# A change to a kernel

A Trainium2 kernel in Tile. Each change is traced through the code before it is run; then its result is given, and at the end why.

## The inputs

From the reference program:

~~~python
D_MODEL = 1024
BATCH = 1
SEQ = 2048
DEPTH = 1
HEAD_DIM = 64
MIX_WIDTH = D_MODEL
FOX_HEADS = (MIX_WIDTH // 2) // HEAD_DIM
SWA_Q_HEADS = (MIX_WIDTH // 2) // HEAD_DIM
SWA_KV_HEADS = 2
SWA_GROUP = SWA_Q_HEADS // SWA_KV_HEADS
WINDOW = 128
Q_BLOCK = 128
ROPE_THETA = 10000.0
RMS_EPS = 1e-6
FOX_W = FOX_HEADS * HEAD_DIM
SWA_W = SWA_Q_HEADS * HEAD_DIM
SWA_KV_W = SWA_KV_HEADS * HEAD_DIM
IN_SIZES = (FOX_W, FOX_W, FOX_W, FOX_HEADS, FOX_W, SWA_W, SWA_KV_W, SWA_KV_W, SWA_W)
IN_WIDTH = FOX_W * 4 + FOX_HEADS + SWA_W * 2 + SWA_KV_W * 2
kernel_name = "hybrid_fox_swa_sink_parallel_heads"
_drawn_inputs = setup_inputs
def setup_inputs(seed: int = 0) -> dict:
    key = jax.random.key(seed)
    ks = jax.random.split(key, 12)
    x = jax.random.normal(ks[0], (BATCH, SEQ, D_MODEL), jnp.float32)
    c = jax.random.normal(ks[1], (BATCH, D_MODEL), jnp.float32)
    positions = jnp.broadcast_to(jnp.arange(SEQ, dtype=jnp.int32)[None, :], (BATCH, SEQ))
    w_ada = jax.random.normal(ks[2], (DEPTH, D_MODEL, 3 * D_MODEL), jnp.float32) * (0.5 * D_MODEL ** -0.5)
    b_ada = jax.random.normal(ks[3], (DEPTH, 3 * D_MODEL), jnp.float32) * 0.02
    g_pre = 1.0 + 0.1 * jax.random.normal(ks[4], (DEPTH, D_MODEL), jnp.float32)
    w_in = jax.random.normal(ks[5], (DEPTH, D_MODEL, IN_WIDTH), jnp.float32) * D_MODEL ** -0.5
    b_fgate = jax.random.uniform(ks[6], (DEPTH, FOX_HEADS), jnp.float32, 1.0, 4.0)
    sinks = jax.random.normal(ks[7], (DEPTH, SWA_Q_HEADS), jnp.float32)
    w_out = jax.random.normal(ks[8], (DEPTH, MIX_WIDTH, D_MODEL), jnp.float32) * MIX_WIDTH ** -0.5
    g_post = 1.0 + 0.1 * jax.random.normal(ks[9], (DEPTH, D_MODEL), jnp.float32)
    return {"x": x, "c": c, "positions": positions, "w_ada": w_ada, "b_ada": b_ada,
            "g_pre": g_pre, "w_in": w_in, "b_fgate": b_fgate, "sinks": sinks,
            "w_out": w_out, "g_post": g_post}
def setup_inputs(seed=0):
    import zlib
    import numpy as np
    out = dict(_drawn_inputs(seed))
    spreads = {}
    factors = {'sinks': 8.0}
    for name, (base, spread) in spreads.items():
        noise = np.random.default_rng([zlib.crc32(name.encode()), seed]).standard_normal(out[name].shape)
        drawn = base * np.exp(spread * noise) if base else spread * noise
        out[name] = __import__('jax').numpy.asarray(drawn.astype(out[name].dtype))
    for name, factor in factors.items():
        out[name] = (out[name] * factor).astype(out[name].dtype)
    return out
~~~

## The kernel

This version passes the check below. Parts that the changes do not touch are left out, as marked.

~~~python
import math
from contextlib import ExitStack
import concourse.bass as bass
import concourse.tile as tile
from concourse import mybir
from concourse.bass_isa import ReduceOp
from concourse.masks import make_identity
from concourse._compat import with_exitstack
F32 = mybir.dt.float32
F32R = mybir.dt.float32r
F16 = mybir.dt.float16
BF16 = mybir.dt.bfloat16
I32 = mybir.dt.int32
AF = mybir.ActivationFunctionType
ALU = mybir.AluOpType
AX = mybir.AxisListType
P = 128
S = 2048
D = 1024
KT = D // P
NB = S // P
CH = 512
NCH = S // CH
HALF = 1024
EPS = 1e-6
PS_SCALE = 2.0 ** -25
NEG = -1.0e30
VB = P + 8
LIFT = 10.0 * math.log(2.0)
LIFT_A = 3.0 * math.log(2.0)
XA, XB, XC = 2.0 ** 15, 2.0 ** 6, 2.0 ** -5
XM, XR, VW = 66, 69, 129
TWO_PI = 2.0 * math.pi
OFF_QA, OFF_KA, OFF_VA, OFF_FA, OFF_ZA = 0, 512, 1024, 1536, 1544
OFF_QB, OFF_KB, OFF_VB, OFF_ZB = 2056, 2568, 2696, 2824
# ... lines 36 to 52 left out
):
    nc = tc.nc
    V, A, G, PE, SP = nc.vector, nc.scalar, nc.gpsimd, nc.tensor, nc.sync
    xs, os_ = x[0], out[0]
    w_ada0, w_in0, w_out0 = w_ada[0], w_in[0], w_out[0]
    DRAM = bass.MemoryType.DRAM
    PSUM = bass.MemoryType.PSUM
    dram = ctx.enter_context(tc.tile_pool(name="dram", bufs=1, space=DRAM))
    bkx = ExitStack()
    ps_bk = bkx.enter_context(tc.tile_pool(name="ps_bk", bufs=1, space=PSUM, reuse_waits="tile"))
    psx = ExitStack()
    ps_x = psx.enter_context(tc.tile_pool(name="ps_x", bufs=5, space=PSUM, reuse_waits="tile"))
    const = ctx.enter_context(tc.tile_pool(name="const", bufs=1))
    small = ctx.enter_context(tc.tile_pool(name="small", bufs=4))
    o_d = [dram.tile([CH, D], F32, name=f"o_d{t}") for t in range(NCH)]
    z_d = dram.tile([KT, P, S], F32, name="z_d")
    cs_d = dram.tile([32, S], F32, name="cs_d")
    sn_d = dram.tile([2, 32, S], F32, name="sn_d")
    mx_d = [dram.tile([P, 1], F32, name=f"mx_d{n}") for n in range(3)]
    gg_d = dram.tile([P, D], F32, name="gg_d")
    def sm(n, tag):
        return small.tile([P, n], F32, tag=tag, name=tag)
    def pow2_floor(dst, src, bits_tag):
        t = sm(1, bits_tag)
        V.tensor_scalar(t[:], src, 1.0e-30, None, op0=ALU.max)
        V.tensor_scalar(dst.bitcast(I32), t[:].bitcast(I32), 0x7F800000, None, op0=ALU.bitwise_and)
    def rsqrt_mean(dst, ss, n):
        v = sm(n, "rs_v")
        V.tensor_scalar(v[:], ss, 1.0 / D, EPS, op0=ALU.mult, op1=ALU.add)
        y = sm(n, "rs_y")
        h = small.tile([P, n], I32, tag="rs_h", name="rs_h")
        V.tensor_scalar(h[:], v[:].bitcast(I32), 1, None, op0=ALU.logical_shift_right)
        V.tensor_scalar(y[:].bitcast(I32), h[:], -1, 0x5F3759DF, op0=ALU.mult, op1=ALU.add)
        for it in range(3):
            t = sm(n, "rs_t")
            V.tensor_tensor(t[:], y[:], y[:], op=ALU.mult)
            V.tensor_tensor(t[:], t[:], v[:], op=ALU.mult)
            V.tensor_scalar(t[:], t[:], -0.5, 1.5, op0=ALU.mult, op1=ALU.add)
            y2 = dst if it == 2 else sm(n, "rs_y")
            V.tensor_tensor(y2[:], y[:], t[:], op=ALU.mult)
            y = y2
    right = ExitStack()
    hpool = right.enter_context(tc.tile_pool(name="hpool", bufs=1, side="right"))
    wpool = right.enter_context(tc.tile_pool(name="wpool", bufs=2, side="right"))
    wpq = right.enter_context(tc.tile_pool(name="wpq", bufs=1, side="right"))
    mxp = right.enter_context(tc.tile_pool(name="mxp", bufs=3, side="right"))
    early = ExitStack()
    def early_pool(name, bufs):
        return early.enter_context(tc.tile_pool(name=name, bufs=bufs, side="right", reuse_waits="tile"))
    xin, hst, vbw = early_pool("xin", 5), early_pool("hst", 3), early_pool("vbw", 1)
    swx = ExitStack()
    swc = swx.enter_context(tc.tile_pool(name="swc", bufs=1))
    hT = [hpool.tile([P, 2, KT, CH], F16, name=f"hT{i}") for i in range(NCH)]
    cosT = swc.tile([P, S], F32, name="cosT")
    sinT = swc.tile([P, S], F32, name="sinT")
    pH = const.tile([P, 1], F32, name="pH")
    Gp = const.tile([P, KT], F32, name="Gp")
    Shp = const.tile([P, KT], F32, name="Shp")
    ident = const.tile([P, P], F32, name="ident")
    identb = const.tile([P, P], BF16, name="identb")
    identh = const.tile([P, P], F16, name="identh")
    dmaskT = const.tile([P, P], BF16, name="dmaskT")
    lift = const.tile([P, 1], F32, name="lift")
    pfl = const.tile([P, 1], F32, name="pfl")
    csum = const.tile([P, 8, NB], F32, name="csum")
    dmask = const.tile([P, P], BF16, name="dmask")
    triu = const.tile([P, P], F32, name="triu")
    ones = const.tile([P, P], F32, name="ones")
    sil = const.tile([P, KT], F32, name="sil")
    kf = const.tile([P, 1], F32, name="kf")
    bmask = const.tile([P, 2 * P], F32, name="bmask")
    bfg = const.tile([P, 8], F32, name="bfg")
    snk = const.tile([P, 8], F32, name="snk")
    def kappa(pw, name):
        kap = const.tile([P, 1], F32, name=f"kap_{name}")
        V.tensor_scalar(kap[:], pw[:], pH[:], 0.125, op0=ALU.mult, op1=ALU.mult)
        return kap
    bk = [ps_bk.tile([P, CH], F32, name=f"bk{n}") for n in range(3)]
    held, order_ = set(), [0, 1, 2]
    def bank(hold=False):
        n = next(n for n in order_ if n not in held)
        order_.remove(n)
        order_.append(n)
        if hold:
            held.add(n)
        return n
    def release(n):
        held.discard(n)
        order_.remove(n)
        order_.append(n)
    late = []
    def after(n, f):
        late.append([n, f])
    def tick():
        now = [f for n, f in late if n <= 1]
        late[:] = [[n - 1, f] for n, f in late if n > 1]
        for f in now:
            f()
    wq = {}
    kaps_seen = []
    def w_load(key, pieces):
        width = VB if key == "vb" else P
        raw = (vbw if key == "vb" else wpool).tile([P, KT, width], F32, tag="wraw", name=f"wr_{key}")
        o = 0
        for col0, n in pieces:
            G.dma_start(raw[:, :, o:o + n], w_in0[:, col0:col0 + n].rearrange("(k p) n -> p k n", p=P))
            o += n
        wq[key] = [raw]
    def w_max(key):
        mx = sm(1, "w_mx")
        V.tensor_reduce(mx[:], wq[key][0][:], axis=AX.XY, op=ALU.max, apply_absolute_value=True)
        md = mx_d[len(kaps_seen) % 3]
        kaps_seen.append(key)
        G.dma_start(md[:], mx[:])
        wq[key].append(md)
    def w_back(key):
        mxr = mxp.tile([P, P], F32, tag="mxr", name="mxr")
        G.dma_start(mxr[:], wq[key].pop().rearrange("p o -> (p o)").partition_broadcast(P))
        wq[key].append(mxr)
    def w_split(key, floor):
        raw, mxr = wq[key]
# ... lines 174 to 184 left out
        whl = pool.tile([P, 2, KT, width], F16, tag="whl", name=f"wh_{key}")
# ... lines 186 to 189 left out
    scl, isc, czs, facs, kaps = {}, {}, {}, {}, {}
    def col(name):
        return const.tile([P, 1], F32, name=name)
# ... lines 193 to 214 left out
    def pieces(key):
        kind, j = key[:2], int(key[2:] or 0)
        if kind == "vb":
            return [(OFF_VB, P), (OFF_FA, 8)]
        if kind == "qk":
            return [(OFF_QA + j * 64, 64), (OFF_KA + j * 64, 64)]
        return [({"qb": OFF_QB, "kb": OFF_KB, "va": OFF_VA, "za": OFF_ZA, "zb": OFF_ZB}[kind] + j * P, P)]
    def proj_units(key, ci, evac):
        st_ = {}
        def unit(k):
            if k == 0:
                st_[0] = bank(True)
            whl, ps = wq[key], bk[st_[0]][:]
            for n, (a, b) in enumerate(((0, 0), (0, 1), (1, 0))):
                PE.matmul(ps, whl[:, a, k, :], hT[ci][:, b, k, :],
                          start=(k == 0 and n == 0), stop=(k == KT - 1 and n == 2))
            if k == KT - 1:
                evac(ps, lambda: release(st_[0]))
        return [lambda k=k: unit(k) for k in range(KT)]
    def value_units(key, ci, dst):
        st_ = {}
        def unit(n_):
            if n_ == 0:
                st_[0] = bank(True)
# ... lines 239 to 248 left out
                def low():
                    for h in range(2):
                        V.scalar_tensor_tensor(lo[:, :, h], pv4[:, :, h], PS_SCALE, hi[:, :, h],
                                               op0=ALU.mult, op1=ALU.subtract)
                    release(st_[0])
                after(2, low)
        return [lambda n=n: unit(n) for n in range(8)]
    def evac_z(kt, key, ci):
        def evac(ps, free):
            t = op_.tile([P, CH], F32, tag="tz", name="tz")
            def mul():
                V.scalar_tensor_tensor(t[:], t[:], 1.0, ps, op0=ALU.add, op1=ALU.mult)
                free()
                G.dma_start(z_d[kt, :, ci * CH:(ci + 1) * CH], t[:])
            after(1, lambda: A.activation(t[:], ps, AF.Tanh, scale=czs[key][:]))
            after(2, mul)
        return evac
    xt, rstd = {}, {}
    def load_x(t):
        xt[t] = xin.tile([P, D], F32, tag="xt", name=f"xt{t}")
        SP.dma_start(xt[t][:], xs[t * P:(t + 1) * P, :])
    def squares(ci):
        rstd[ci] = sm(4, "ss"), sm(4, "rst")
        for u in range(4):
            junk = hst.tile([P, D], BF16, tag="junk", name="junk", bufs=1)
            A.activation(junk[:], xt[ci * 4 + u][:], AF.Square, accum_out=rstd[ci][0][:, u:u + 1])
    def normal(ci):
        ss, rst = rstd.pop(ci)
        rsqrt_mean(rst, ss[:], 4)
        for u in range(4):
            t = ci * 4 + u
            V.tensor_scalar(xt[t][:], xt[t][:], rst[:, u:u + 1], None, op0=ALU.mult)
    def turn_x(ci, k):
        px = ps_x.tile([P, CH], F32, tag="x", name="px")
        for u in range(4):
            PE.transpose(px[:, u * P:(u + 1) * P], xt[ci * 4 + u][:, k * P:(k + 1) * P], ident[:])
        hf = hst.tile([P, CH], F32, tag="hf", name="hf")
        def split():
            V.tensor_copy(hT[ci][:, 0, k, :], hf[:])
            V.tensor_tensor(hT[ci][:, 1, k, :], hf[:], hT[ci][:, 0, k, :], op=ALU.subtract)
        after(1, lambda: A.activation(hf[:], px[:], AF.Identity, scale=Gp[:, k:k + 1], bias=Shp[:, k:k + 1]))
        after(2, split)
    start = ExitStack()
    st = start.enter_context(tc.tile_pool(name="start", bufs=1, reuse_waits="tile"))
    wad = start.enter_context(tc.tile_pool(name="wad", bufs=8, reuse_waits="tile"))
    with tc.manual_schedule():
        rows = st.tile([P, P], F32, name="rows")
        posi = st.tile([P, CH], I32, name="posi")
        ifr = st.tile([P, 1], F32, name="ifr")
# ... lines 298 to 304 left out
        def load_ada(half, k):
            wa[half, k] = wad.tile([P, D], F32, tag="wa", name=f"wa{half}{k}")
            SP.dma_start(wa[half, k][:], w_ada0[k * P:(k + 1) * P, half * D:(half + 1) * D])
# ... lines 308 to 322 left out
        cols = st.tile([P, 40], F32, name="cols")
        V.tensor_copy(cols[:], bk[0][:, :40])
        th = st.tile([P, KT], F32, name="th")
        A.activation(th[:], cols[:, 0:8], AF.Tanh, scale=0.5)
        hc = st.tile([P, KT], F32, name="hc")
# ... lines 328 to 338 left out
        zero = st.tile([P, 2 * P], F32, name="zero")
        V.memset(zero[:], 0.0)
        bm1 = st.tile([P, 2 * P], F32, name="bm1")
        G.affine_select(bm1[:], zero[:], [[-1, 2 * P]], ALU.is_ge, NEG, base=P, channel_multiplier=1)
        G.affine_select(bmask[:], bm1[:], [[1, 2 * P]], ALU.is_ge, NEG, base=-1, channel_multiplier=-1)
        dm32 = st.tile([P, P], F32, name="dm32")
        G.affine_select(dm32[:], zero[:, :P], [[-1, P]], ALU.is_ge, NEG, base=0, channel_multiplier=1)
        dm32t = st.tile([P, P], F32, name="dm32t")
        G.affine_select(dm32t[:], zero[:, :P], [[1, P]], ALU.is_ge, NEG, base=0, channel_multiplier=-1)
        G.affine_select(triu[:], ones[:], [[1, P]], ALU.is_ge, 0.0, base=0, channel_multiplier=-1)
        ang = st.tile([P, CH], F32, name="ang")
        kh = st.tile([P, CH], F32, name="kh")
        kl = st.tile([P, CH], F32, name="kl")
        V.tensor_copy(ang[:], posi[:])
        V.tensor_scalar(ang[:], ang[:], ifr[:], None, op0=ALU.mult)
        MAGIC = 1.5 * 2.0 ** 23
# ... lines 355 to 360 left out
        for _ in range(3):
# ... lines 362 to 369 left out
        PI_IN = 3.1415925
        V.tensor_scalar(ang[:], ang[:], PI_IN, -PI_IN, op0=ALU.min, op1=ALU.max)
        sp_ = st.tile([P, CH], F32, name="sp_")
        sn_ = st.tile([P, CH], F32, name="sn_")
        cs_ = st.tile([P, CH], F32, name="cs_")
# ... lines 375 to 389 left out
        acc = st.tile([P, D], F32, name="acc")
# ... lines 391 to 404 left out
        def col8(name):
            return st.tile([P, KT], F32, name=name)
# ... lines 407 to 418 left out
        bmx = st.tile([P, 1], F32, name="bmx")
        V.tensor_reduce(bmx[:], bnd[:], axis=AX.X, op=ALU.max)
        PE.transpose(bk[0][0:1, 0:P], bmx[:], ident[:])
        bm = st.tile([1, 1], F32, name="bm")
# ... lines 423 to 425 left out
        ipH = st.tile([P, 1], F32, name="ipH")
# ... lines 427 to 444 left out
    def open_fox():
        early.close()
        fxv = right.enter_context(tc.tile_pool(name="fxv", bufs=1, side="right", reuse_waits="tile"))
        vt = fx["vt"] = fxv.tile([P, NB, 8, VW], F16, name="vt")
        lk = fx["lk"] = fxv.tile([P, NB, XR], F16, name="lk")
        fx["lq"] = [fxv.tile([P, 4, XR], F16, name=f"lq{n}") for n in range(2)]
# ... lines 451 to 457 left out
    def va_units(j, ci):
        rows_ = slice(4 * ci, 4 * ci + 4)
        heads = slice(2 * j, 2 * j + 2)
        return value_units(f"va{j}", ci, lambda: (fx["vt"][:, rows_, heads, 0:64], fx["vt"][:, rows_, heads, 65:VW]))
    swa = ExitStack()
    def swa_pool(name, bufs, **kw):
        return swa.enter_context(tc.tile_pool(name=name, bufs=bufs, reuse_waits="tile", **kw))
    op_ = swa_pool("op", 3)
    onp = swa_pool("onp", 4)
    stp = swa_pool("stp", 2)
# ... lines 468 to 473 left out
    fl = fap.tile([P, NB, 8], F32, name="fl")
    kst = [kvp.tile([P, 2, S], F16, name=f"kst{g}") for g in range(2)]
    vb = kvp.tile([P, NB, 2, P], F16, name="vb")
    def evac_rope(ci, finish, pool):
        cols_ = slice(ci * CH, (ci + 1) * CH)
        def evac(ps, free):
            qf = swt.tile([P, CH], F32, tag="qf", name="qf")
            qs = swt.tile([P, CH], F32, tag="qs", name="qs")
            qc = op_.tile([P, CH], F32, tag="tz", name="qc")
            stg = pool.tile([P, 2, CH], F16, tag="st", name="stb")
            def copy():
                A.activation(qf[:], ps, AF.Copy, scale=PS_SCALE)
                for r in range(4):
                    SP.dma_start(qs[32 * r:32 * r + 32, :], qf[32 * (r ^ 1):32 * (r ^ 1) + 32, :])
            def cos():
                V.scalar_tensor_tensor(qc[:], ps, PS_SCALE, cosT[:, cols_], op0=ALU.mult, op1=ALU.mult)
                free()
            def low():
                V.tensor_tensor(stg[:, 1, :], qc[:], stg[:, 0, :], op=ALU.subtract)
                finish(stg)
            after(1, copy)
            after(2, cos)
            after(5, lambda: G.tensor_tensor(qs[:], qs[:], sinT[:, cols_], op=ALU.mult))
            after(6, lambda: V.tensor_tensor(qc[:], qc[:], qs[:], op=ALU.add))
            after(7, lambda: A.activation(stg[:, 0, :], qc[:], AF.Copy))
            after(8, low)
        return evac
    def kb_units(ci):
        cols_ = slice(ci * CH, (ci + 1) * CH)
        def finish(stg):
            for g in range(2):
                for h in range(2):
                    SP.dma_start(kst[g][64 * h:64 * h + 64, :, cols_], stg[64 * g:64 * g + 64, :, :])
        return proj_units("kb", ci, evac_rope(ci, finish, stp))
    def vb_units(ci):
        st_ = {}
        def unit(n_):
            u = n_ // 2
            if n_ % 4 == 0:
# ... lines 513 to 522 left out
                def high():
                    for h in range(2):
                        A.activation(vb[:, t0:t0 + 2, h, 0:64], ps2[:, :, 64 * h:64 * h + 64], AF.Copy, scale=PS_SCALE)
                def low():
                    for h in range(2):
                        V.scalar_tensor_tensor(vb[:, t0:t0 + 2, h, 64:128], ps2[:, :, 64 * h:64 * h + 64], PS_SCALE,
                                               vb[:, t0:t0 + 2, h, 0:64], op0=ALU.mult, op1=ALU.subtract)
                    V.scalar_tensor_tensor(fl[:, t0:t0 + 2, :], ps2[:, :, P:VB], kf[:],
                                           bfg[:].unsqueeze(1).broadcast_to([P, 2, 8]), op0=ALU.mult, op1=ALU.add)
                    release(n)
# ... lines 533 to 535 left out
    def gates():
        nf = fap.tile([P, NB, 8], F32, name="nf")
        V.tensor_scalar(nf[:], fl[:], -1.0, None, op0=ALU.mult)
        na = fap.tile([P, NB, 8], F32, name="na")
        V.tensor_tensor(na[:], fl[:], nf[:], op=ALU.min)
        def logs():
            A.activation(na[:], na[:], AF.Exp)
            A.activation(na[:], na[:], AF.Ln, bias=1.0)
        def sums():
# ... lines 545 to 549 left out
            cm = fap.tile([P, 2, NB, 8], F32, name="cm")
            V.tensor_copy(cm[:].rearrange("p a t h -> p (a t h)"), pc[:, 0:2 * P])
            tot = fap.tile([P, 8], F32, name="tot")
            V.memset(tot[:], 0.0)
            def add4(t0):
                for t in range(t0, t0 + 4):
                    V.tensor_tensor(csum[:, :, t], cm[:, 0, t, :], tot[:], op=ALU.add)
                    V.tensor_tensor(tot[:], tot[:], cm[:, 1, t, :], op=ALU.add)
# ... lines 558 to 562 left out
    def qb_units(j, ci):
        def finish(stg):
            ab[j, ci] = stg
        return proj_units(f"qb{j}", ci, evac_rope(ci, finish, abp))
    class Window:
        def __init__(self, j, i):
            self.j, self.i, self.g = j, i, j // 2
            self.k0 = max(i - 1, 0)
            self.w = (i + 1 - self.k0) * P
            self.nk = self.w // P
        def scores(self):
            w, i = self.w, self.i
            self.pss = ps_s.tile([P, 2, CH], F32, tag="s", name="pss")
            q, qo = ab[self.j, i // 4], (i % 4) * P
            for n, (a, b) in enumerate(((0, 0), (0, 1), (1, 0))):
                for h in range(2):
                    r = slice(64 * h, 64 * h + 64)
                    PE.matmul(self.pss[:, h, :w], q[r, a, qo:qo + P],
                              kst[self.g][r, b, self.k0 * P:(i + 1) * P], start=(n == 0), stop=(n == 2))
        def maxima(self):
            w, moff = self.w, 2 * P - self.w
            key = f"qb{self.j}"
            snk2 = snk[:, 2 * self.j:2 * self.j + 2]
            self.sm_ = sws.tile([P, 2, 2 * P + 1], F32, tag="ss", name="sm_")
            G.tensor_copy(self.sm_[:, :, w:w + 1], snk2.unsqueeze(2))
            m = sm(2, "b_m")
            for h in range(2):
                V.tensor_tensor_reduce(self.sm_[:, h, :w], self.pss[:, h, :w], bmask[:, moff:], scale=scl[key][:],
                                       scalar=snk2[:, h:h + 1], op0=ALU.add, op1=ALU.max, accum_out=m[:, h:h + 1])
            self.nb = sm(2, "b_nb")
            V.tensor_scalar(self.nb[:], m[:], -1.0, LIFT, op0=ALU.mult, op1=ALU.add)
        def exps(self):
            w, nb_ = self.w, self.nb
            self.rs = sm(2, "b_rs")
            for h in range(2):
                A.activation(self.sm_[:, h, :w + 1], self.sm_[:, h, :w + 1], AF.Exp, bias=nb_[:, h:h + 1],
                             accum_out=self.rs[:, h:h + 1])
        def turn(self):
            nk = self.nk
            px = ps_t.tile([P, 4, P], F32, tag="t", name="pxb")
            for h in range(2):
                for b in range(nk):
                    PE.transpose(px[:, h * nk + b, :], self.sm_[:, h, b * P:(b + 1) * P], ident[:])
            self.ptt = ptp.tile([P, 8, P], F16, tag="pt", name="ptb")
            hi, lo = self.ptt[:, 0:2 * nk, :], self.ptt[:, 2 * nk:4 * nk, :]
            def low():
                V.tensor_tensor(lo, px[:, 0:2 * nk, :], hi, op=ALU.subtract)
                self.rinv = sm(2, "b_ri")
                V.reciprocal(self.rinv[:], self.rs[:])
            after(2, lambda: A.activation(hi, px[:, 0:2 * nk, :], AF.Copy))
            after(3, low)
        def pv(self):
            nk, j, i = self.nk, self.j, self.i
            po = ps_pv.tile([P, 2, 64], F32, tag="pv", name="pob")
            for h in range(2):
                for b in range(nk):
                    for n, (pp_, vv) in enumerate(((0, 0), (0, 1), (1, 0))):
                        PE.matmul(po[:, h, :], self.ptt[:, (pp_ * 2 + h) * nk + b, :],
                                  vb[:, self.k0 + b, self.g, 64 * vv:64 * vv + 64],
                                  start=(b == 0 and n == 0), stop=(b == nk - 1 and n == 2))
            def out_():
                on = onp.tile([P, P], F32, tag="on", name="on")
                V.tensor_tensor(on[:].rearrange("p (h d) -> p h d", h=2), po[:],
                                self.rinv[:].unsqueeze(2).broadcast_to([P, 2, 64]), op=ALU.mult)
                G.dma_start(o_d[i // 4][(i % 4) * P:(i % 4 + 1) * P, (4 + j) * P:(5 + j) * P], on[:])
            after(1, out_)
    pkeys, punits = [], []
    def add(key, us):
        if key not in pkeys and key not in ("kb", "vb"):
            at = len(punits) - (24 if key[:2] == "za" else 0)
            for n, (lead, f) in enumerate(((42, lambda: w_load(key, pieces(key))), (30, lambda: w_max(key)),
                                           (20, lambda: w_back(key)), (8, lambda: w_done(key)))):
                if key != "zb0" or lead == 8:
                    events.setdefault(max(at - lead, n), []).append(f)
        if key not in pkeys:
            pkeys.append(key)
        punits.extend(us)
    events = {}
# ... lines 641 to 645 left out
    def at_slice(n, f):
        events.setdefault(n, []).append(f)
# ... lines 648 to 669 left out
    N_PRO = len(punits)
# ... lines 671 to 678 left out
    N_SWA = len(punits)
    for ci in range(2):
        add("va3", va_units(3, ci))
    def evac_qk(hd, ci):
        cols_ = slice(ci * CH, (ci + 1) * CH)
        def evac(ps, free):
            T = Ts[hd % 2]
            stg = stp.tile([P, 2, CH], F16, tag="st", name="stq")
            def lo():
                V.scalar_tensor_tensor(stg[:, 1, :], ps, PS_SCALE, stg[:, 0, :], op0=ALU.mult, op1=ALU.subtract)
                free()
                for n in range(2):
                    SP.dma_start(T[0:64, n, cols_], stg[0:64, 0, :])
                SP.dma_start(T[64:128, 3, cols_], stg[64:128, 0, :])
                SP.dma_start(T[0:64, 2:4, cols_], stg[64:128, :, :])
                SP.dma_start(T[64:128, 1, cols_], stg[0:64, 1, :])
            after(1, lambda: A.activation(stg[:, 0, :], ps, AF.Copy, scale=PS_SCALE))
            after(2, lo)
        return evac
    def qk_units(hd, ci):
        return proj_units(f"qk{hd}", ci, evac_qk(hd, ci))
    def za_units(hd, n):
        j, ci = hd // 2, 2 * (hd % 2) + n
        return proj_units(f"za{j}", ci, evac_z(j, f"za{j}", ci))
# ... lines 703 to 708 left out
    for hd in range(1, 9):
# ... lines 710 to 715 left out
    pos = [0]
    def fill(n, each=None):
        for _ in range(n):
            for f in events.pop(pos[0], []):
                f()
            punits[pos[0]]()
            pos[0] += 1
            if each:
                each()
    cnt = [0]
    def tick2():
        cnt[0] += 1
        if cnt[0] % 2 == 0:
            tick()
    swa_order = tc.manual_schedule()
    with swa_order:
        fill(N_PRO, tick2)
        for _ in range(4):
            tick()
        psx.close()
        ps_s = swa_pool("ps_s", 1, space=PSUM)
# ... lines 737 to 739 left out
        NW = len(windows)
# ... lines 741 to 759 left out
        tick()
        fill(5)
        windows[NW - 2].pv()
        tick()
        fill(5)
        tick()
        fill(6)
        windows[NW - 1].pv()
        tick()
        tick()
    swa.close()
    swx.close()
    fox = ExitStack()
    def fox_pool(name, bufs, **kw):
        return fox.enter_context(tc.tile_pool(name=name, bufs=bufs, reuse_waits="tile", **kw))
    ps_st = fox_pool("ps_st", 2, space=PSUM)
    ps_po = fox_pool("ps_po", 1, space=PSUM)
    op_ = fox_pool("opa", 2)
    stp = fox_pool("stpa", 3)
    fxq = fox_pool("fxq", 1, side="right")
    fxp = fox_pool("fxp", 2, side="right")
    fxh = fox_pool("fxh", 4, side="right")
    gat = fox_pool("gat", 1, side="right")
    gacc = gat.tile([P, D], F32, name="gacc")
    gw = {}
    def gate_load(k):
        gw[k] = gat.tile([P, D], F32, tag="gw", name=f"gw{k}")
        src = {KT: b_ada[0, 2 * D:3 * D].partition_broadcast(P), KT + 1: g_post[0].partition_broadcast(P)}
        G.dma_start(gw[k][:], src[k] if k in src else w_ada0[k * P:(k + 1) * P, 2 * D:3 * D])
    def gate_use(k):
        if k == 0:
            V.tensor_scalar(gacc[:], gw[k][:], sil[:, 0:1], None, op0=ALU.mult)
        elif k < KT:
            V.scalar_tensor_tensor(gacc[:], gw[k][:], sil[:, k:k + 1], gacc[:], op0=ALU.mult, op1=ALU.add)
        elif k == KT:
            for n in range(2):
                cc = slice(n * CH, (n + 1) * CH)
                pg = bk[bank()][:]
                PE.matmul(pg, ones[:], gacc[:, cc], start=True, stop=True)
                V.tensor_tensor(gw[k][:, cc], pg, gw[k][:, cc], op=ALU.add)
            V.tensor_copy(gacc[:], gw[k][:])
        else:
            V.tensor_tensor(gacc[:], gacc[:], gw[k][:], op=ALU.mult)
            G.dma_start(gg_d[:], gacc[:])
    def ext_rows(src, dst):
        px = bk[bank()][:]
        for u in range(4):
            PE.matmul(px[0:XR, u * P:(u + 1) * P], src[:, u, :], identh[:], start=True, stop=True)
        after(1, lambda: A.activation(dst, px[64:XR, :], AF.Copy))
    vt, lk, lq = fx["vt"], fx["lk"], fx["lq"]
    Ts = [fxq.tile([P, 4, S], F16, name=f"T{n}") for n in range(2)]
    def key_limbs(hd):
        cv = sm(NB, "a_cv")
        V.tensor_scalar(cv[:], csum[:, hd, :], isc[f"qk{hd}"][:], None, op0=ALU.mult)
        for col, x_, nx in ((64, XA, True), (65, XB, True), (68, XC, False)):
            V.tensor_scalar(lk[:, :, col], cv[:], 1.0 / x_, None, op0=ALU.mult)
            if nx:
                cv2 = sm(NB, "a_cv")
                V.scalar_tensor_tensor(cv2[:], lk[:, :, col], -x_, cv[:], op0=ALU.mult, op1=ALU.add)
                cv = cv2
    def key_rows(hd, c_):
        ext_rows(lk[:, 4 * c_:4 * c_ + 4, :], Ts[hd % 2][64:XR, 2, c_ * CH:(c_ + 1) * CH])
    mxt = {}
    def max_units(hd, ci):
        T = Ts[hd % 2]
        def seg(u, pc):
            if (u, pc) == (0, 0):
                mxt[hd, ci] = sm(16, "a_m")
            m3 = mxt[hd, ci][:].rearrange("p (u c) -> p u c", u=4)
            i = 4 * ci + u
            w = CH if pc < ci else (u + 1) * P
            mx = bk[bank()][:]
            PE.matmul(mx[:, :w], T[0:XM, 0, i * P:(i + 1) * P], T[0:XM, 2, pc * CH:pc * CH + w],
                      start=True, stop=pc < ci)
            if pc == ci:
                PE.matmul(mx[:, w - P:w], identb[:], dmask[:], start=False, stop=True)
            V.tensor_reduce(m3[:, u, pc:pc + 1], mx[:, :w], axis=AX.X, op=ALU.max)
# ... lines 837 to 849 left out
        def ext():
            ext_rows(lq[ci % 2], T[64:XR, 0, ci * CH:(ci + 1) * CH])
# ... lines 852 to 854 left out
    class Step:
        def __init__(self, hd, ci, blocks, first, last):
            self.hd, self.ci, self.first, self.last = hd, ci, first, last
            self.blocks, o = [], 0
            for b in blocks:
                u0 = max(0, b - 4 * ci)
                self.blocks.append((b, u0, o))
                o += CH - u0 * P
            self.w = o
        def scores(self):
            T, ci = Ts[self.hd % 2], self.ci
            self.st = ps_st.tile([P, 2 * CH], F32, tag="st", name="sta")
            for b, u0, o in self.blocks:
                w = CH - u0 * P
                kb_ = slice(b * P, (b + 1) * P)
                qc = slice(ci * CH + u0 * P, (ci + 1) * CH)
                diag = b >= 4 * ci
                PE.matmul(self.st[:, o:o + w], T[:, 3, kb_], T[:, 1, qc], start=True, stop=False)
                PE.matmul(self.st[:, o:o + w], T[0:XR, 2, kb_], T[0:XR, 0, qc], start=False, stop=not diag)
                if diag:
                    PE.matmul(self.st[:, o:o + P], identb[:], dmaskT[:], start=False, stop=True)
        def exp32(self):
            self.p32 = fxp.tile([P, 2 * CH], F32, tag="p32", name="p32")
            A.activation(self.p32[:, :self.w], self.st[:, :self.w], AF.Exp, scale=scl[f"qk{self.hd}"][:], bias=lift[:])
        def exp16(self):
            self.ph = fxh.tile([P, 2, 2 * CH], F16, tag="ph", name="pha")
            A.activation(self.ph[:, 0, :self.w], self.st[:, :self.w], AF.Exp, scale=scl[f"qk{self.hd}"][:], bias=lift[:])
        def low(self):
            V.tensor_tensor(self.ph[:, 1, :self.w], self.p32[:, :self.w], self.ph[:, 0, :self.w], op=ALU.subtract)
        def pv(self):
            hd, ph = self.hd, self.ph
            if self.first:
                self.po_[0] = ps_po.tile([P, 4, 65], F32, tag="po", name="poa")
            po = self.po_[0]
            for n, (b, u0, o) in enumerate(self.blocks):
                for u in range(u0, 4):
                    pq = slice(o + (u - u0) * P, o + (u - u0 + 1) * P)
                    PE.matmul(po[:, u, :], ph[:, 0, pq], vt[:, b, hd, 0:65],
                              start=(self.first and n == 0 and u == 0), stop=False)
                    PE.matmul(po[:, u, 0:64], ph[:, 0, pq], vt[:, b, hd, 65:VW], start=False, stop=False)
                    PE.matmul(po[:, u, :], ph[:, 1, pq], vt[:, b, hd, 0:65], start=False,
                              stop=(self.last and n == len(self.blocks) - 1))
            if self.last:
                rinv = sm(4, "a_ri")
                V.reciprocal(rinv[:], po[:, :, 64])
                on = op_.tile([P, 4, 64], F32, tag="ona", name="ona")
                V.tensor_tensor(on[:], po[:, :, 0:64], rinv[:].unsqueeze(2).broadcast_to([P, 4, 64]), op=ALU.mult)
                SP.dma_start(o_d[self.ci][:, hd * 64:(hd + 1) * 64].rearrange("(u p) d -> p u d", p=P), on[:])
        po_ = {}
    steps = []
    for hd in range(8):
        for ci in range(NCH):
            bl = [[b, b + 1] for b in range(0, 4 * ci + 4, 2)]
            steps += [Step(hd, ci, b, n == 0, n == len(bl) - 1) for n, b in enumerate(bl)]
    NS = len(steps) // 8
    munits, ext = [], None
    for hd in range(8):
        for ci in range(NCH):
            us, ext2 = max_units(hd, ci)
            munits += us[:2] + ([ext] if ext else []) + us[2:]
            ext = ext2
    munits.append(ext)
    M_HEAD, M_LEAD, PV_LAG = 44, 26, 2
    with tc.manual_schedule():
        mi = 0
        for n in range(2):
            for c_ in range(NCH):
                ext_rows(lq[0], Ts[n][64:XR, 0, c_ * CH:(c_ + 1) * CH])
                tick()
        fill(8, tick2)
        key_limbs(0)
        for c_ in range(NCH):
            key_rows(0, c_)
            tick()
        while pos[0] < N_V3 or mi < M_LEAD:
            if pos[0] < N_V3:
                fill(1)
            if mi < M_LEAD and pos[0] >= N_QK0 - 10:
                munits[mi]()
                mi += 1
            tick2()
        for _ in range(3):
            tick()
        steps[0].scores()
        p0, p_tot = pos[0], len(punits) - pos[0]
        w_all = sum(s.w for s in steps)
        w_acc = 0
        for s, stp_ in enumerate(steps):
            hd, r = divmod(s, NS)
            w_acc += stp_.w
            npn = p0 + min(p_tot, 48 * 8 * w_acc // w_all) - pos[0]
            m_goal = min(len(munits), M_LEAD + int(round((s + 1) * M_HEAD / NS)))
            todo = []
            nmn = m_goal - mi
            a = b = 0
            while a < npn or b < nmn:
                if b >= nmn or (a < npn and a * nmn <= b * npn):
                    todo.append(lambda: fill(1))
                    a += 1
                else:
                    todo.append(munits[mi + b])
                    b += 1
            mi = m_goal
            half = (len(todo) + 1) // 2
            if r == 2 and hd + 1 < 8:
                key_limbs(hd + 1)
            if s + 1 < len(steps):
                steps[s + 1].scores()
            stp_.exp32()
            tick()
            if s:
                steps[s - 1].low()
            for u in todo[:half]:
                u()
            stp_.exp16()
            tick()
            if s >= PV_LAG:
                steps[s - PV_LAG].pv()
            for u in todo[half:]:
                u()
            if 3 <= r < 7 and hd + 1 < 8:
                key_rows(hd + 1, r - 3)
            if s % 8 == 0 and s // 8 < KT + 2:
                gate_load(s // 8)
            if s % 8 == 6 and s // 8 < KT + 2:
                gate_use(s // 8)
        assert pos[0] == len(punits) and mi == len(munits) and not events
        tick()
        tick()
        steps[-1].low()
        for n in range(PV_LAG, 0, -1):
            steps[-n].pv()
    fox.close()
    bkx.close()
    right.close()
    ps_mm = ctx.enter_context(tc.tile_pool(name="ps_y", bufs=2, space=PSUM, reuse_waits="tile"))
    ps_s = ctx.enter_context(tc.tile_pool(name="ps_o", bufs=2, space=PSUM, reuse_waits="tile"))
    def out_pool(name, bufs, side):
        return ctx.enter_context(tc.tile_pool(name=name, bufs=bufs, side=side, reuse_waits="tile"))
    wo = out_pool("wo", 1, "right")
    wor = out_pool("wor", 2, "right")
    oin = out_pool("oin", 2, "left")
    yp = out_pool("yp", 2, "left")
    wohl = wo.tile([P, 2, KT, D], F32R, name="wohl")
    for k in range(KT):
        raw = wor.tile([P, D], F32, tag="raw", name="woraw")
        SP.dma_start(raw[:], w_out0[k * P:(k + 1) * P, :])
        fac = facs[f"za{k}" if k < 4 else f"zb{k - 4}"]
        A.activation(wohl[:, 0, k, :], raw[:], AF.Copy, scale=fac[:])
        V.scalar_tensor_tensor(wohl[:, 1, k, :], raw[:], fac[:], wohl[:, 0, k, :].bitcast(F32),
                               op0=ALU.mult, op1=ALU.subtract)
    gg = wo.tile([P, D], F32, name="gg2")
    SP.dma_start(gg[:], gg_d[:])
    for t in range(NB):
        rows_ = slice(t * P, (t + 1) * P)
        onat = oin.tile([P, D], F32, tag="onat", name="onat")
        SP.dma_start(onat[:], o_d[t // 4][(t % 4) * P:(t % 4 + 1) * P, :])
        zc = oin.tile([P, KT, P], F32, tag="zc", name="zc")
        SP.dma_start(zc[:], z_d[:, :, rows_].rearrange("k p n -> p k n"))
        pot = ps_s.tile([P, KT, P], F32, tag="s", name="pot")
        for k in range(KT):
            PE.transpose(pot[:, k, :], onat[:, k * P:(k + 1) * P], ident[:])
        V.tensor_tensor(zc[:], pot[:], zc[:], op=ALU.mult)
        ohl = oin.tile([P, 2, KT, P], F32R, tag="ohl", name="ohl")
        A.activation(ohl[:, 0], zc[:], AF.Copy)
        V.tensor_tensor(ohl[:, 1], zc[:], ohl[:, 0].bitcast(F32), op=ALU.subtract)
        xr = yp.tile([P, D], F32, tag="xr", name="xr")
        SP.dma_start(xr[:], xs[rows_, :])
        yg = yp.tile([P, D], F32, tag="yg", name="yg")
        ss = sm(2, "y_ss")
        for n in range(2):
            py = ps_mm.tile([P, CH], F32, tag="mm", name="py")
            cc = slice(n * CH, (n + 1) * CH)
            for k in range(KT):
                for m_, (a, b) in enumerate(((0, 0), (0, 1), (1, 0))):
                    PE.matmul(py[:], ohl[:, a, k, :], wohl[:, b, k, cc],
                              start=(k == 0 and m_ == 0), stop=(k == KT - 1 and m_ == 2))
            junk = yp.tile([P, CH], BF16, tag="yj", name="yj")
            A.activation(junk[:], py[:], AF.Square, accum_out=ss[:, n:n + 1])
            V.tensor_tensor(yg[:, cc], py[:], gg[:, cc], op=ALU.mult)
        V.tensor_tensor(ss[:, 0:1], ss[:, 0:1], ss[:, 1:2], op=ALU.add)
        rst = sm(1, "y_rs")
        rsqrt_mean(rst, ss[:, 0:1], 1)
        V.scalar_tensor_tensor(yg[:], yg[:], rst[:], xr[:], op0=ALU.mult, op1=ALU.add)
        SP.dma_start(os_[rows_, :], yg[:])
_INS = ["x", "c", "positions", "w_ada", "b_ada", "g_pre", "w_in", "b_fgate", "sinks", "w_out", "g_post"]
_OUTS = [((1, S, D), "float32")]
def kernel(**inputs):
    import numpy as _np
    import concourse.bacc as _bacc
    import concourse.tile as _tile
    from concourse import mybir as _mybir
    from concourse.bass_utils import run_bass_kernel_spmd as _run
    nc = _bacc.Bacc("TRN2", target_bir_lowering=False, num_devices=1)
    arrays, args = {}, []
    for name in _INS:
        a = _np.ascontiguousarray(inputs[name])
        arrays[f"in_{name}_dram"] = a
        args.append(nc.dram_tensor(f"in_{name}_dram", a.shape, _mybir.dt.from_np(a.dtype), kind="ExternalInput").ap())
    freq = _np.array([[10000.0 ** (-(j % 32) / 32.0)] for j in range(P)], _np.float32)
    arrays["in_freq_dram"] = freq
    args.append(nc.dram_tensor("in_freq_dram", freq.shape, _mybir.dt.from_np(freq.dtype), kind="ExternalInput").ap())
    for i, (shape, dtype) in enumerate(_OUTS):
        dt = _mybir.dt.from_np(_np.dtype(dtype))
        args.append(nc.dram_tensor(f"out_{i}_dram", shape, dt, kind="ExternalOutput").ap())
    with _tile.TileContext(nc) as tc:
        hybrid_layer(tc, *args)
    r = _run(nc, [arrays], core_ids=[0])
    return r.results[0]["out_0_dram"]
~~~

## The check

Each version is built for the chip and then run in the instruction-level simulator with its race detector on. The run must end, and the outputs must be finite and agree with the reference within bounds. A version can fail by a data race, a semaphore race, a deadlock, NaN or inf, wrong values, a read of memory that it has not written, or a refusal by the build. The simulator fills memory that was never written with NaN and refuses most reads of bytes that still belong to an earlier tile. Tile gives a tile its slot at its first write; tiles of one tag take their slots in the order in which the code first writes them, while other ready work may be reordered; a deadlock over slots is found when the kernel is built.

## Change 1, to the kernel above

~~~diff
--- before.py
+++ after.py
@@ -69,7 +69,6 @@
     cs_d = dram.tile([32, S], F32, name="cs_d")
     sn_d = dram.tile([2, 32, S], F32, name="sn_d")
     mx_d = [dram.tile([P, 1], F32, name=f"mx_d{n}") for n in range(3)]
-    gg_d = dram.tile([P, D], F32, name="gg_d")
     def sm(n, tag):
         return small.tile([P, n], F32, tag=tag, name=tag)
     def pow2_floor(dst, src, bits_tag):
@@ -92,7 +91,8 @@
             V.tensor_tensor(y2[:], y[:], t[:], op=ALU.mult)
             y = y2
     right = ExitStack()
-    hpool = right.enter_context(tc.tile_pool(name="hpool", bufs=1, side="right"))
+    hpx = ExitStack()
+    hpool = hpx.enter_context(tc.tile_pool(name="hpool", bufs=1))
     wpool = right.enter_context(tc.tile_pool(name="wpool", bufs=2, side="right"))
     wpq = right.enter_context(tc.tile_pool(name="wpq", bufs=1, side="right"))
     mxp = right.enter_context(tc.tile_pool(name="mxp", bufs=3, side="right"))
@@ -774,12 +774,14 @@
         return fox.enter_context(tc.tile_pool(name=name, bufs=bufs, reuse_waits="tile", **kw))
     ps_st = fox_pool("ps_st", 2, space=PSUM)
     ps_po = fox_pool("ps_po", 1, space=PSUM)
-    op_ = fox_pool("opa", 2)
-    stp = fox_pool("stpa", 3)
+    foxl, foxo = ExitStack(), ExitStack()
+    op_ = foxl.enter_context(tc.tile_pool(name="opa", bufs=2, reuse_waits="tile"))
+    stp = foxl.enter_context(tc.tile_pool(name="stpa", bufs=3, reuse_waits="tile"))
     fxq = fox_pool("fxq", 1, side="right")
-    fxp = fox_pool("fxp", 2, side="right")
-    fxh = fox_pool("fxh", 4, side="right")
     gat = fox_pool("gat", 1, side="right")
+    fxs = ExitStack()
+    fxp = fxs.enter_context(tc.tile_pool(name="fxp", bufs=2, side="right", reuse_waits="tile"))
+    fxh = fxs.enter_context(tc.tile_pool(name="fxh", bufs=4, side="right", reuse_waits="tile"))
     gacc = gat.tile([P, D], F32, name="gacc")
     gw = {}
     def gate_load(k):
@@ -800,7 +802,6 @@
             V.tensor_copy(gacc[:], gw[k][:])
         else:
             V.tensor_tensor(gacc[:], gacc[:], gw[k][:], op=ALU.mult)
-            G.dma_start(gg_d[:], gacc[:])
     def ext_rows(src, dst):
         px = bk[bank()][:]
         for u in range(4):
@@ -915,6 +916,101 @@
             ext = ext2
     munits.append(ext)
     M_HEAD, M_LEAD, PV_LAG = 44, 26, 2
+    def w_slot(n):
+        return oio["w"][:, n // KT, n % KT, :]
+    def open_out():
+        nonlocal op_, stp
+        foxl.close()
+        hpx.close()
+        wo = foxo.enter_context(tc.tile_pool(name="wo", bufs=1, reuse_waits="tile"))
+        op_ = foxo.enter_context(tc.tile_pool(name="opo", bufs=2, reuse_waits="tile"))
+        stp = foxo.enter_context(tc.tile_pool(name="stpo", bufs=3, reuse_waits="tile"))
+        oio["w"] = wo.tile([P, 2, KT, D], F32R, name="wohl")
+    w_raw = {}
+    def w_out_load(m):
+        k, cc = m // 2, slice((m % 2) * CH, (m % 2 + 1) * CH)
+        w_raw[m] = stp.tile([P, CH], F32, tag="st", name=f"wo{m}")
+        SP.dma_start(w_raw[m][:], w_out0[k * P:(k + 1) * P, cc])
+    def w_out_split(m):
+        k, cc = m // 2, slice((m % 2) * CH, (m % 2 + 1) * CH)
+        fac = facs[f"za{k}" if k < 4 else f"zb{k - 4}"]
+        raw, hi = w_raw.pop(m), w_slot(k)[:, cc]
+        A.activation(hi, raw[:], AF.Copy, scale=fac[:])
+        V.scalar_tensor_tensor(w_slot(8 + k)[:, cc], raw[:], fac[:], hi.bitcast(F32), op0=ALU.mult, op1=ALU.subtract)
+    oio = {}
+    class Out:
+        def __init__(self, t):
+            self.t = t
+        def load(self):
+            t = self.t
+            rows_ = slice(t * P, (t + 1) * P)
+            self.o = Ts[0][:, t % 2, :].bitcast(F32)
+            SP.dma_start(self.o, o_d[t // 4][(t % 4) * P:(t % 4 + 1) * P, :])
+            self.z = Ts[0][:, 2 + t % 2, :].bitcast(F32).rearrange("p (k n) -> p k n", k=KT)
+            SP.dma_start(self.z, z_d[:, :, rows_].rearrange("k p n -> p k n"))
+        def turn(self, h):
+            px = bk[bank()][:].rearrange("p (k n) -> p k n", k=4)
+            ks = slice(4 * h, 4 * h + 4)
+            for k in range(4):
+                PE.transpose(px[:, k, :], self.o[:, (4 * h + k) * P:(4 * h + k + 1) * P], ident[:])
+            if h == 0:
+                self.hl = [wpool.tile([P, KT, P], F32R, tag=tag, name=f"oz_{tag}") for tag in ("wraw", "whl")]
+            hi, lo = self.hl[0][:, ks, :], self.hl[1][:, ks, :]
+            after(1, lambda: V.tensor_tensor(self.z[:, ks, :], px, self.z[:, ks, :], op=ALU.mult))
+            after(2, lambda: A.activation(hi, self.z[:, ks, :], AF.Copy))
+            after(3, lambda: V.tensor_tensor(lo, self.z[:, ks, :], hi.bitcast(F32), op=ALU.subtract))
+        def product(self, n, k):
+            cc = slice(n * CH, (n + 1) * CH)
+            if k == 0:
+                self.b = bank(True)
+                if n == 0:
+                    self.ss = sm(2, "y_ss")
+                else:
+                    self.x = oio["x"]()
+                    SP.dma_start(self.x[:], xs[self.t * P:(self.t + 1) * P, :])
+            py, b = bk[self.b][:], self.b
+            for m_, (i, j) in enumerate(((0, 0), (0, 1), (1, 0))):
+                PE.matmul(py, self.hl[i][:, k, :], w_slot(8 * j + k)[:, cc],
+                          start=(k == 0 and m_ == 0), stop=(k == KT - 1 and m_ == 2))
+            if k < KT - 1:
+                return
+            def evac():
+                if n == 0:
+                    self.y = oio["y"]()
+                junk = stp.tile([P, 2, CH], BF16, tag="st", name="yj")
+                A.activation(junk[:, 0, :], py, AF.Square, accum_out=self.ss[:, n:n + 1])
+                V.tensor_tensor(self.y[:, cc], py, gacc[:, cc], op=ALU.mult)
+                release(b)
+            after(1, evac)
+            if n == 1:
+                after(3, self.store)
+        def store(self):
+            ss, y = self.ss, self.y
+            V.tensor_tensor(ss[:, 0:1], ss[:, 0:1], ss[:, 1:2], op=ALU.add)
+            rst = sm(1, "y_rs")
+            rsqrt_mean(rst, ss[:, 0:1], 1)
+            V.scalar_tensor_tensor(y[:], y[:], rst[:], self.x[:], op0=ALU.mult, op1=ALU.add)
+            SP.dma_start(os_[self.t * P:(self.t + 1) * P, :], y[:])
+    outs = [Out(t) for t in range(NB)]
+    ounits = []
+    for t in range(NB):
+        for q in range(16):
+            ounits.append(lambda t=t, q=q: outs[t].product(q // 8, q % 8))
+            if t + 1 < NB and q in (4, 7):
+                ounits.append(lambda t=t, q=q: outs[t + 1].turn(int(q == 7)))
+    opos = [0]
+    N_IN = 2 * 18
+    oio["x"] = lambda: wpq.tile([P, D], F32, tag="whl", name="xr")
+    oio["y"] = lambda: gat.tile([P, D], F32, tag="gw", name="yg")
+    def ofill(n, each=None):
+        for _ in range(n):
+            n_, q = divmod(opos[0], 18)
+            if q == 0 and n_ + 2 < NB:
+                outs[n_ + 2].load()
+            ounits[opos[0]]()
+            opos[0] += 1
+            if each:
+                each()
     with tc.manual_schedule():
         mi = 0
         for n in range(2):
@@ -937,19 +1033,22 @@
             tick()
         steps[0].scores()
         p0, p_tot = pos[0], len(punits) - pos[0]
-        w_all = sum(s.w for s in steps)
+        w_all = sum(s.w for s in steps[:7 * NS])
         w_acc = 0
         for s, stp_ in enumerate(steps):
             hd, r = divmod(s, NS)
             w_acc += stp_.w
-            npn = p0 + min(p_tot, 48 * 8 * w_acc // w_all) - pos[0]
+            npn = p0 + min(p_tot, 14 + p_tot * w_acc // w_all) - pos[0]
+            fil = fill
+            if hd == 7 and r >= 8:
+                npn, fil = N_IN * (r - 7) // (NS - 8) - opos[0], ofill
             m_goal = min(len(munits), M_LEAD + int(round((s + 1) * M_HEAD / NS)))
             todo = []
             nmn = m_goal - mi
             a = b = 0
             while a < npn or b < nmn:
                 if b >= nmn or (a < npn and a * nmn <= b * npn):
-                    todo.append(lambda: fill(1))
+                    todo.append(lambda: fil(1))
                     a += 1
                 else:
                     todo.append(munits[mi + b])
@@ -974,69 +1073,41 @@
                 u()
             if 3 <= r < 7 and hd + 1 < 8:
                 key_rows(hd + 1, r - 3)
+            if hd == 7 and r == 0:
+                open_out()
+            if hd == 7 and 1 <= r <= 8:
+                w_out_split(2 * r - 2)
+                w_out_split(2 * r - 1)
+            if hd == 7 and r < 8:
+                w_out_load(2 * r)
+                w_out_load(2 * r + 1)
+            if hd == 7 and r in (4, 5):
+                outs[r - 4].load()
+            if hd == 7 and r == 6:
+                outs[0].turn(0)
+                outs[0].turn(1)
             if s % 8 == 0 and s // 8 < KT + 2:
                 gate_load(s // 8)
             if s % 8 == 6 and s // 8 < KT + 2:
                 gate_use(s // 8)
-        assert pos[0] == len(punits) and mi == len(munits) and not events
-        tick()
+        assert pos[0] == len(punits) and mi == len(munits) and opos[0] == N_IN and not events
         tick()
         steps[-1].low()
         for n in range(PV_LAG, 0, -1):
             steps[-n].pv()
+        tick()
+        tick()
+        fxs.close()
+        oiop = fox_pool("oio", 2, side="right")
+        oio["x"] = lambda: oiop.tile([P, D], F32, tag="xr", name="xr")
+        oio["y"] = lambda: oiop.tile([P, D], F32, tag="yg", name="yg")
+        ofill(len(ounits) - opos[0], tick2)
+        for _ in range(4):
+            tick()
+    foxo.close()
     fox.close()
     bkx.close()
     right.close()
-    ps_mm = ctx.enter_context(tc.tile_pool(name="ps_y", bufs=2, space=PSUM, reuse_waits="tile"))
-    ps_s = ctx.enter_context(tc.tile_pool(name="ps_o", bufs=2, space=PSUM, reuse_waits="tile"))
-    def out_pool(name, bufs, side):
-        return ctx.enter_context(tc.tile_pool(name=name, bufs=bufs, side=side, reuse_waits="tile"))
-    wo = out_pool("wo", 1, "right")
-    wor = out_pool("wor", 2, "right")
-    oin = out_pool("oin", 2, "left")
-    yp = out_pool("yp", 2, "left")
-    wohl = wo.tile([P, 2, KT, D], F32R, name="wohl")
-    for k in range(KT):
-        raw = wor.tile([P, D], F32, tag="raw", name="woraw")
-        SP.dma_start(raw[:], w_out0[k * P:(k + 1) * P, :])
-        fac = facs[f"za{k}" if k < 4 else f"zb{k - 4}"]
-        A.activation(wohl[:, 0, k, :], raw[:], AF.Copy, scale=fac[:])
-        V.scalar_tensor_tensor(wohl[:, 1, k, :], raw[:], fac[:], wohl[:, 0, k, :].bitcast(F32),
-                               op0=ALU.mult, op1=ALU.subtract)
-    gg = wo.tile([P, D], F32, name="gg2")
-    SP.dma_start(gg[:], gg_d[:])
-    for t in range(NB):
-        rows_ = slice(t * P, (t + 1) * P)
-        onat = oin.tile([P, D], F32, tag="onat", name="onat")
-        SP.dma_start(onat[:], o_d[t // 4][(t % 4) * P:(t % 4 + 1) * P, :])
-        zc = oin.tile([P, KT, P], F32, tag="zc", name="zc")
-        SP.dma_start(zc[:], z_d[:, :, rows_].rearrange("k p n -> p k n"))
-        pot = ps_s.tile([P, KT, P], F32, tag="s", name="pot")
-        for k in range(KT):
-            PE.transpose(pot[:, k, :], onat[:, k * P:(k + 1) * P], ident[:])
-        V.tensor_tensor(zc[:], pot[:], zc[:], op=ALU.mult)
-        ohl = oin.tile([P, 2, KT, P], F32R, tag="ohl", name="ohl")
-        A.activation(ohl[:, 0], zc[:], AF.Copy)
-        V.tensor_tensor(ohl[:, 1], zc[:], ohl[:, 0].bitcast(F32), op=ALU.subtract)
-        xr = yp.tile([P, D], F32, tag="xr", name="xr")
-        SP.dma_start(xr[:], xs[rows_, :])
-        yg = yp.tile([P, D], F32, tag="yg", name="yg")
-        ss = sm(2, "y_ss")
-        for n in range(2):
-            py = ps_mm.tile([P, CH], F32, tag="mm", name="py")
-            cc = slice(n * CH, (n + 1) * CH)
-            for k in range(KT):
-                for m_, (a, b) in enumerate(((0, 0), (0, 1), (1, 0))):
-                    PE.matmul(py[:], ohl[:, a, k, :], wohl[:, b, k, cc],
-                              start=(k == 0 and m_ == 0), stop=(k == KT - 1 and m_ == 2))
-            junk = yp.tile([P, CH], BF16, tag="yj", name="yj")
-            A.activation(junk[:], py[:], AF.Square, accum_out=ss[:, n:n + 1])
-            V.tensor_tensor(yg[:, cc], py[:], gg[:, cc], op=ALU.mult)
-        V.tensor_tensor(ss[:, 0:1], ss[:, 0:1], ss[:, 1:2], op=ALU.add)
-        rst = sm(1, "y_rs")
-        rsqrt_mean(rst, ss[:, 0:1], 1)
-        V.scalar_tensor_tensor(yg[:], yg[:], rst[:], xr[:], op0=ALU.mult, op1=ALU.add)
-        SP.dma_start(os_[rows_, :], yg[:])
 _INS = ["x", "c", "positions", "w_ada", "b_ada", "g_pre", "w_in", "b_fgate", "sinks", "w_out", "g_post"]
 _OUTS = [((1, S, D), "float32")]
 def kernel(**inputs):
~~~

### Trace

1. The diff in order.
 - `gg_d` is removed, with its DMA out.
 - `hpool` moves to the left side, in its own stack `hpx`.
 - `opa` and `stpa` go into `foxl`. `fxp` and `fxh` are opened after `gat`, in `fxs`.
 - New: `open_out`, `w_out_load`, `w_out_split`, class `Out`, `ounits`, `ofill`. They use `Ts[0]`, `wpool` tags `wraw`/`whl`, `wpq` tag `whl`, `gat` tag `gw`, `stp` tag `st`, and banks `bk`.
 - Pacing: `14 + p_tot * w_acc // w_all`, with `w_all` over 7 heads. Head 7 gets 36 output units in r = 8..19.
 - Tail: three ticks in all, `fxs.close()`, pool `oio`, then the remaining output units. The old output phase is removed.

2. Pool order. Left: const, small, hpool, swc, then start/swa pools, which close before `foxl` opens. `open_out` closes `foxl`, then `hpx`: last opened, first closed. Right: wpool, wpq, mxp, fxv, fxq, gat, fxp, fxh; `fxs` is on top when closed and `oio` replaces it. The end closes `foxo`, `fox`, `bkx`, `right`, which is consistent.

3. Space. hpool is 4 × 16 KiB = 64 KiB whichever side it is on. After `open_out` the left holds wo = 2·8·1024·4 = 64 KiB, opo 2 KiB (only `ona`) and stpo 3 × 2 KiB. Before it were 64 + 6 + 6. `oio` takes 2·(4+4) = 16 KiB where fxp and fxh took 8 + 16. No growth.

4. Does `open_out` cut off a live user of the old pools? It runs at hd 7, r = 0, after both ticks. The pacing reaches `p_tot` by s = 139 at the latest. The last `evac_z` has its tile from the old `op_`; its `after(1)` and `after(2)` run in the two ticks of s = 140 at the latest, before `open_out`. The hT reads are already emitted. Closed.

5. Does the faster pacing overwrite `Ts` too early? The loop around `add` is partly left out. From `qk_units` (32 per head) and `za_units` (16), 48 units per head with a last group of 16 gives `p_tot` near 352, about 50.3 per head plus 14. Step widths: ci0 896+384, ci1 3328, ci2 5376, ci3 7424, sum 17408. Take qk7 (writes `Ts[1]`) against head 5, the worst lead. If its units come first, in group 288.., ci0 ends at unit 296. After r = 11 of head 5, w is 5.5735 heads: 14 + 280 = 294. After r = 12 it is 297. So the evac is queued no earlier than r = 12 and writes T two ticks later. Head 5 reads keys 0..511 last in step r = 13, whose scores are emitted at the top of r = 12. Chunk 1 ends at 304, near 5.77; its last read is emitted at r = 14, from 5.69. Chunk 2 ends at 312, near 5.93, against 5.81 for r = 16. Chunk 3 falls in head 6. With the chunks in this order, za units among them only bring them later. Maxima of head 5 end near its r = 8. The overwrite stays behind the reads.

6. Is anything now late? The new count is above the old 48-per-head count throughout, so maxima and key rows find their qk data earlier.

7. Burst at s = 0: npn = 14 + 2 = 16, nmn = 2, so todo has 18, half 9. The first half is 8 fills and one max unit: block A ends and holds a bank. The second half is 8 fills, block B in a second bank; the max unit takes the third. A is released at the first tick of s = 1 or the second; with a new block C before B's release, the max unit after it would need A's bank. A ends before the second tick of s = 0 (`after(1)`), so `after(2)` is the first tick of s = 1, before any fill there. `bank()` always finds one.

8. `Out.load` uses `Ts[0]`. Head 7 and its maxima use `Ts[1]`; head 6's last scores come at s = 138, and `key_rows` needs `hd + 1 < 8`. A row [2048] F16 is 4096 bytes = 1024 F32: shapes agree, slots t%2 for o and 2+t%2 for z.

9. Are all rows of `o_d` written before they are read? ci0 of head 7 is steps r = 0,1; its `pv` comes at r = 3. Loads of tiles 0 and 1 come at r = 4, 5. Tile 2 loads at r = 8, tile 3 at position 18, r = 14: all `o_d[0]`. Tile 4 loads after the last `pv`. `z_d` is complete by s = 140. DRAM tiles carry the tracked order.

10. Reuse of the `Ts[0]` slots. Tile 0 turns at r = 6; mul, hi, lo run in the ticks r7a, r7b, r8a. The load of tile 2 is in r = 8's todo, after r8a. Later, turn(1) is position 9 of 18 and the overwriting load is position 0 of the next tile: in head 7, r = 11 to r = 14; in the tail, at least four ticks for three stages. Closed for both.

11. Can a px bank be taken before its `after(1)` read? In r = 11, turn(1) and product k = 8 (n=1, k=0) share a half, but the tick before released the n=0 bank, so three are free and rotation gives different ones. In the tail, a tick falls either after position 8 or after 9; the first case frees the n=0 bank, the second has already read px. The two turns at r = 6 take two banks, with no held bank and no `bank()` until the next tick. Position 5 is followed directly by a tick or by units without `bank()`.

12. Weights: load m at r, split at r+1, so w_raw holds two of three `st` slots, four tiles never overlap since split precedes load. Products start at r = 8 with k = 0..2, split by r = 3; k = 7 is split at r = 8 and used in r = 10 (position 8). `w_slot(8*j+k)` keeps the pairs hi·hi, hi·lo, lo·hi.

13. hl tiles: two slots per tag, tile t+2 is first written after product(t) is emitted. `wraw` is 4 KiB, as is [KT,P] F32. `xr` in wpq: tile 1's at position 28, tile 0's store already out at r = 15. `yg` in gat: tile 1's first write comes after position 26, r = 16 or later. `gacc` is final at s = 78, the value `gg_d` used to carry. The parts of `w_split` naming its pool are left out; a 4 KiB tile in tag `whl` is no obstacle by the size rule.

14. Tail: tile 1's evac and store need three ticks, which are there. Last store: `after(3)`, four ticks. The counts match: 36·12//12 = 36 = `N_IN`. Max units reach 352 at s = 147, so the assert holds. Operands: VectorE takes one PSUM input; the Trainium skill's PSUM page allows that and forbids GpSimd there, and no new GpSimd access exists. DMAs touch only SBUF and DRAM.

15. Weighing. No new wait points forward in emitted order, so no cycle is seen. The riskiest accesses are the early qk writes into `Ts`, closed by `steps[s + 1].scores()` at the top of the step, and the tile 2 load, closed by the tick at `exp32` of r = 8. What remains open is the closing of `hpool`, opened without `reuse_waits`, inside a manual schedule, and the hidden unit order. A pass is forecast.

Verdict before the run: it passes the check (chance of passing: 80 in 100).

### Result

The version passed the check. It also gave the right result on a Trainium2 chip.

## Why change 1 passed

A near version deadlocked:

~~~text
DeadlockException: Deadlock detected!
Tile xr_15253 (needed by I-15254, InstDMACopy from kernel.py::944) is waiting for a slot of tag 'whl' of pool 'wpq' (bufs=1); all of that tag's slots are held by xr_15204.
If the tiles on a line above must be live at the same time, raise bufs= for their tag or give some of them another tag.
  line 1115, in kernel: with _tile.TileContext(nc) as tc:
~~~

From that version to this one (the hunks that bear on the fault; 7 others are left out):

~~~diff
--- before.py
+++ after.py
@@ -937,10 +945,8 @@
             t = self.t
             rows_ = slice(t * P, (t + 1) * P)
-            self.o = wpool.tile([P, D], F32, tag="wraw", name="onat")
-            SP.dma_start(self.o[:], o_d[t // 4][(t % 4) * P:(t % 4 + 1) * P, :])
-            self.z = wpool.tile([P, KT, P], F32, tag="whl", name="zc")
-            SP.dma_start(self.z[:], z_d[:, :, rows_].rearrange("k p n -> p k n"))
-            self.x = oio["x"]()
-            SP.dma_start(self.x[:], xs[rows_, :])
+            self.o = Ts[0][:, t % 2, :].bitcast(F32)
+            SP.dma_start(self.o, o_d[t // 4][(t % 4) * P:(t % 4 + 1) * P, :])
+            self.z = Ts[0][:, 2 + t % 2, :].bitcast(F32).rearrange("p (k n) -> p k n", k=KT)
+            SP.dma_start(self.z, z_d[:, :, rows_].rearrange("k p n -> p k n"))
         def turn(self, h):
             px = bk[bank()][:].rearrange("p (k n) -> p k n", k=4)
@@ -959,13 +965,17 @@
                 self.b = bank(True)
                 if n == 0:
-                    self.y = oio["y"]()
                     self.ss = sm(2, "y_ss")
+                else:
+                    self.x = oio["x"]()
+                    SP.dma_start(self.x[:], xs[self.t * P:(self.t + 1) * P, :])
             py, b = bk[self.b][:], self.b
             for m_, (i, j) in enumerate(((0, 0), (0, 1), (1, 0))):
-                PE.matmul(py, self.hl[:, i, k, :], w_slot(8 * j + k)[:, cc],
+                PE.matmul(py, self.hl[i][:, k, :], w_slot(8 * j + k)[:, cc],
                           start=(k == 0 and m_ == 0), stop=(k == KT - 1 and m_ == 2))
             if k < KT - 1:
                 return
             def evac():
+                if n == 0:
+                    self.y = oio["y"]()
                 junk = stp.tile([P, 2, CH], BF16, tag="st", name="yj")
                 A.activation(junk[:, 0, :], py, AF.Square, accum_out=self.ss[:, n:n + 1])
@@ -990,11 +1000,11 @@
                 ounits.append(lambda t=t, q=q: outs[t + 1].turn(int(q == 7)))
     opos = [0]
-    N_IN = 2 + 2 * 18
+    N_IN = 2 * 18
     oio["x"] = lambda: wpq.tile([P, D], F32, tag="whl", name="xr")
     oio["y"] = lambda: gat.tile([P, D], F32, tag="gw", name="yg")
     def ofill(n, each=None):
         for _ in range(n):
-            n_, q = divmod(opos[0] - 2, 18)
-            if opos[0] >= 2 and q == 0 and 2 <= n_ + 2 < NB:
+            n_, q = divmod(opos[0], 18)
+            if q == 0 and n_ + 2 < NB:
                 outs[n_ + 2].load()
             ounits[opos[0]]()
@@ -1029,8 +1039,8 @@
             hd, r = divmod(s, NS)
             w_acc += stp_.w
-            npn = p0 + min(p_tot, 8 + p_tot * w_acc // w_all) - pos[0]
+            npn = p0 + min(p_tot, 14 + p_tot * w_acc // w_all) - pos[0]
             fil = fill
-            if hd == 7 and r >= 7:
-                npn, fil = N_IN * (r - 6) // (NS - 7) - opos[0], ofill
+            if hd == 7 and r >= 8:
+                npn, fil = N_IN * (r - 7) // (NS - 8) - opos[0], ofill
             m_goal = min(len(munits), M_LEAD + int(round((s + 1) * M_HEAD / NS)))
             todo = []
@@ -1070,6 +1082,9 @@
                 w_out_load(2 * r)
                 w_out_load(2 * r + 1)
-            if hd == 7 and r in (5, 6):
-                outs[r - 5].load()
+            if hd == 7 and r in (4, 5):
+                outs[r - 4].load()
+            if hd == 7 and r == 6:
+                outs[0].turn(0)
+                outs[0].turn(1)
             if s % 8 == 0 and s // 8 < KT + 2:
                 gate_load(s // 8)
~~~

The tightest place is the input row tile `xr`. During head 7 it comes from `oio["x"] = lambda: wpq.tile([P, D], F32, tag="whl", name="xr")`, and `wpq` has `bufs=1`.

The near version took it in `load`, and `load` ran for tiles 0 and 1 in two consecutive steps (`r in (5, 6)`). The first `xr` is last read in `store` of tile 0, after all sixteen products. In the written order of `tc.manual_schedule()`, the second row's DMA stood before that read. The message names this wait: `xr_15253` needs a slot of tag 'whl' that `xr_15204` holds. That these are tiles 1 and 0 is likely, since the message gives no tile index.

The passing version takes `self.x` in the `else:` branch of `product`, at n = 1, k = 0. Tile 0's is at position 10 (r = 11), and its last product at position 17 (r = 13). `after(3, self.store)` therefore runs at the first tick of r = 15. Tile 1 asks at position 28, in r = 17. The tail uses `oiop` with two slots.

The rule comes from the message, the stated slot rule and the fixed order: a tile's first write needs a free slot, and while it waits it holds up everything written after it on its engine, so the holder's last use must not depend on any of that.

The trace in hindsight. Step 13 decided it: "tile 1's at position 28, tile 0's store already out at r = 15". That is the order the near version lacked, and it recounts correctly.

Step 6 is false in "above the old 48-per-head count throughout". From r = 7 of head 7 both counts are capped at `p_tot`, 352 by the trace's count, so they are equal. Its conclusion stands.

Step 5 rested on a unit order partly left out. Its widths and its counts 294 and 297 recount correctly. Step 13 left the pool chosen in `w_split` open.

The result settles that `hpool` can be closed inside the manual schedule, and that the hidden unit order gives right values, in the simulator and on the chip.

To carry over. When a prefetch in a fixed schedule takes a tile from a pool with `bufs=1`, find the last read of the tile holding the slot and check that it is written before the next tile's first write.
